# A change to a kernel

A Trainium2 kernel in raw Bass. Each change is traced through the code before it is run; then its result is given, and at the end why.

## The inputs

From the reference program:

~~~python
D_MODEL = 1024
BATCH = 1
SEQ = 256
DEPTH = 2
HEAD_DIM = 64
SB_HEADS = 8
DIFF_HEADS = 4
SB_WIDTH = SB_HEADS * HEAD_DIM
DIFF_QK_WIDTH = DIFF_HEADS * 2 * HEAD_DIM
DIFF_VDIM = 2 * HEAD_DIM
DIFF_WIDTH = DIFF_HEADS * DIFF_VDIM
MIX_WIDTH = SB_WIDTH + DIFF_WIDTH
QKV_WIDTH = 3 * SB_WIDTH + 2 * DIFF_QK_WIDTH + DIFF_WIDTH
SPLITS = [SB_WIDTH, 2 * SB_WIDTH, 3 * SB_WIDTH,
          3 * SB_WIDTH + DIFF_QK_WIDTH, 3 * SB_WIDTH + 2 * DIFF_QK_WIDTH]
Q_BLOCK = 128
N_BUCKETS = 32
MAX_DISTANCE = 128
D_FF_DENSE = 2816
N_EXPERTS = 8
TOP_K = 2
D_FF_EXPERT = 3584
MOE_BLOCK = 128
N_DENSE = (DEPTH + 1) // 2
N_MOE = DEPTH // 2
NORM_EPS = 1e-6
kernel_name = "hybrid_stickbreak_diffattn_moe"
_drawn_inputs = setup_inputs
def setup_inputs(seed: int = 0) -> dict:
    key = jax.random.key(seed)
    ks = jax.random.split(key, 24)
    f32 = jnp.float32
    nrm = lambda k, shape, s: jax.random.normal(k, shape, f32) * s
    gain = lambda k, shape: 1.0 + 0.02 * jax.random.normal(k, shape, f32)
    return {
        "x": jax.random.normal(ks[0], (BATCH, SEQ, D_MODEL), f32),
        "w_in": nrm(ks[1], (DEPTH, D_MODEL, QKV_WIDTH), D_MODEL ** -0.5),
        "w_out": nrm(ks[2], (DEPTH, MIX_WIDTH, D_MODEL), MIX_WIDTH ** -0.5),
        "attn_norm": gain(ks[3], (DEPTH, D_MODEL)),
        "ffn_norm": gain(ks[4], (DEPTH, D_MODEL)),
        "sb_out_norm": gain(ks[5], (DEPTH, HEAD_DIM)),
        "diff_subln": gain(ks[6], (DEPTH, DIFF_VDIM)),
        "lambda_q1": nrm(ks[7], (DEPTH, HEAD_DIM), 0.1),
        "lambda_k1": nrm(ks[8], (DEPTH, HEAD_DIM), 0.1),
        "lambda_q2": nrm(ks[9], (DEPTH, HEAD_DIM), 0.1),
        "lambda_k2": nrm(ks[10], (DEPTH, HEAD_DIM), 0.1),
        "rel_bias": nrm(ks[11], (N_BUCKETS, DIFF_HEADS), 0.5),
        "dense_w_gate": nrm(ks[12], (N_DENSE, D_MODEL, D_FF_DENSE), D_MODEL ** -0.5),
        "dense_w_up": nrm(ks[13], (N_DENSE, D_MODEL, D_FF_DENSE), D_MODEL ** -0.5),
        "dense_w_down": nrm(ks[14], (N_DENSE, D_FF_DENSE, D_MODEL), D_FF_DENSE ** -0.5),
        "router_w": nrm(ks[15], (N_MOE, D_MODEL, N_EXPERTS), D_MODEL ** -0.5),
        "expert_w_gate": nrm(ks[16], (N_MOE, N_EXPERTS, D_MODEL, D_FF_EXPERT), D_MODEL ** -0.5),
        "expert_w_up": nrm(ks[17], (N_MOE, N_EXPERTS, D_MODEL, D_FF_EXPERT), D_MODEL ** -0.5),
        "expert_w_down": nrm(ks[18], (N_MOE, N_EXPERTS, D_FF_EXPERT, D_MODEL), D_FF_EXPERT ** -0.5),
        "final_norm": gain(ks[19], (D_MODEL,)),
    }
def setup_inputs(seed=0):
    import zlib
    import numpy as np
    out = dict(_drawn_inputs(seed))
    spreads = {}
    factors = {'lambda_q2': 3.016, 'final_norm': 2.843}
    for name, (base, spread) in spreads.items():
        noise = np.random.default_rng([zlib.crc32(name.encode()), seed]).standard_normal(out[name].shape)
        drawn = base * np.exp(spread * noise) if base else spread * noise
        out[name] = __import__('jax').numpy.asarray(drawn.astype(out[name].dtype))
    for name, factor in factors.items():
        out[name] = (out[name] * factor).astype(out[name].dtype)
    return out
~~~

## The kernel

This version passes the check below. Parts that the changes do not touch are left out, as marked.

~~~python
from contextlib import ExitStack
import math
import numpy as np
import concourse.bass as bass
from concourse import mybir
F32 = mybir.dt.float32
F32R = mybir.dt.float32r
BF16 = mybir.dt.bfloat16
I32 = mybir.dt.int32
ALU = mybir.AluOpType
ACT = mybir.ActivationFunctionType
AX = mybir.AxisListType
P = 128
D = 1024
S = 256
TT = S // P
# ... lines 17 to 22 left out
FE = 3584
NE = 8
EPS = 1e-6
CH = 512
# ... lines 27 to 34 left out
E_CH = FE // CH
PROJ = 12
WOUT = 4
DENSE_GU = 4 * D_FULL + 2
# ... lines 39 to 46 left out
NOT_CHOSEN = 1000.0
# ... lines 48 to 51 left out
C_ID, C_NTRI, C_NONE, C_TRIS, C_ONE, C_IOTA = (P * i for i in range(6))
C_REV = 6 * P
C_E = C_REV + NE
C_LE = C_E + NE
# ... lines 56 to 89 left out
def build(nc, x, w_in, w_out, attn_norm, ffn_norm, sb_out_norm, diff_subln, lambda_q1, lambda_k1,
          lambda_q2, lambda_k2, rel_bias, dense_w_gate, dense_w_up, dense_w_down, router_w,
          expert_w_gate, expert_w_up, expert_w_down, final_norm, consts, out):
    with ExitStack() as ctx:
        def sb(name, shape, dt=F32, stack=ctx):
            return stack.enter_context(nc.sbuf_tensor(name, shape, dt))
        def sem(name):
            return ctx.enter_context(nc.semaphore(name))
# ... lines 98 to 101 left out
        hn = sb("hn", [P, TT, D])
# ... lines 103 to 113 left out
        ps = ctx.enter_context(nc.psum_tensor("ps", [P, 8, 512], F32))
# ... lines 115 to 117 left out
        with ExitStack() as phase:
# ... lines 119 to 136 left out
            with ExitStack() as early:
                lam_in = sb("lam_in", [P, 4, DEPTH, HD], F32, early)
                lam_pr = sb("lam_pr", [P, 2, DEPTH, HD], F32, early)
                lam_s = sb("lam_s", [P, 2, DEPTH], F32, early)
                lam_e = sb("lam_e", [P, 2, DEPTH], F32, early)
                lam_d = sb("lam_d", [P, DEPTH], F32, early)
                bkt = sb("bkt", [N_BUCKETS + 1, 384 + DF_HEADS], F32, early)
                vrow = sb("vrow", [DF_HEADS, 384], F32, early)
                flip = sb("flip", [P, P], F32, early)
            att = sp_("att", [P, 2, 2, ZW])
            wd = sp_("wd", [P, 2, S])
        with ExitStack() as phase:
            hT_hi = sb("hT_hi", [P, FT, S], F32R, phase)
            hT_lo = sb("hT_lo", [P, FT, S], F32R, phase)
            zero = sb("zero", [P, D], F32, phase)
        until_experts.close()
        with ExitStack() as phase:
            def se(name, shape, dt=F32):
                return sb(name, shape, dt, phase)
            xe_hi = se("xe_hi", [P, KT, P], F32R)
            xe_lo = se("xe_lo", [P, KT, P], F32R)
            with ExitStack() as first_block:
                rows3 = sb("rows3", [P, 3, TT, D], BF16, first_block)
                rest = sb("rest", [P, TT, D], F32, first_block)
            y_of = se("y_of", [P, 2, TT, D])
            ye_hi = se("ye_hi", [P, D], F32R)
            with ExitStack() as router:
                rT = sb("rT", [P, KT, S], F32, router)
            xrow = se("xrow", [P, D])
            yrow = se("yrow", [P, D])
# ... lines 167 to 174 stand in the diff
            rw = se("rw", [P, KT, NE])
            lgT = se("lgT", [NE, S])
            lg = se("lg", [P, TT, NE])
# ... lines 178 to 186 stand in the diff
            counts = se("counts", [P, 2, P], BF16)
            gg1, gg = se("gg1", [P, TT, NE]), se("gg", [P, TT, NE])
            pm1, posm0, posm = se("pm1", [P, TT, NE]), se("posm0", [P, TT, NE]), se("posm", [P, TT, NE])
            cnt = se("cnt", [P, NE])
            nb1, nb2, nbe = se("nb1", [P, NE]), se("nb2", [P, NE]), se("nbe", [P, NE])
# ... lines 192 to 209 left out
        x_rows = nc.dram_tensor("x_rows", (MAX_BLOCKS * P, D), F32, kind="Internal").ap()
        y_rows = nc.dram_tensor("y_rows", (MAX_BLOCKS * P, D), F32, kind="Internal").ap()
# ... lines 212 to 217 left out
        iota = cst[:, C_IOTA:C_IOTA + P]
        raw_in = [sem(f"raw_in{i}") for i in range(RAW)]
        hi_ready, lo_ready, piece_used = sem("hi_ready"), sem("lo_ready"), sem("piece_used")
        x_in = [sem("x_in0"), sem("x_in1")]
        cst_in, small_in, lam_ld, bkt_in = (sem(n) for n in ("cst_in", "small_in", "lam_ld", "bkt_in"))
        ident_in = sem("ident_in")
        rw_in = sem("rw_in")
        gain_first, gain_in = sem("gain_first"), sem("gain_in")
        x_done, tile0_done = [sem("x_done0"), sem("x_done1")], sem("tile0_done")
        eps_done, row_rstd_done = sem("eps_done"), sem("row_rstd_done")
        row_ss_done = sem("row_ss_done")
        ss_done, head_sums, head_rstd_done, sb_rows = (sem(n) for n in ("ss_done", "head_sums", "head_rstd_done", "sb_rows"))
        rows_done = [sem("rows_done0"), sem("rows_done1")]
        t_done, t_hi, t_lo = sem("t_done"), sem("t_hi"), sem("t_lo")
        proj_saved, proj_saved2 = sem("proj_saved"), sem("proj_saved2")
        z_done, absz_done, ln_done, sp_done, spm_done, tri_done, a_done, am_done, pv_done = (
            sem(n) for n in ("z_done", "absz_done", "ln_done", "sp_done", "spm_done", "tri_done", "a_done", "am_done", "pv_done"))
        z0_done, zd0_done, v_df_saved = sem("z0_done"), sem("zd0_done"), sem("v_df_saved")
        sbo_saved = sem("sbo_saved")
        zd_done, mx_done, e_done, w_done, wt_done, wt_saved, pvd_done = (
            sem(n) for n in ("zd_done", "mx_done", "e_done", "w_done", "wt_done", "wt_saved", "pvd_done"))
        lam_sum, lam_exp = sem("lam_sum"), sem("lam_exp")
        vrow_mm, vrow_done, scratch_done, bias_in = sem("vrow_mm"), sem("vrow_done"), sem("scratch_done"), sem("bias_in")
        bias_mm, bias_done = sem("bias_mm"), sem("bias_done")
        silu_done, hid_done, hT_hi_done, hT_lo_done = (
            sem(n) for n in ("silu_done", "hid_done", "hT_hi_done", "hT_lo_done"))
        rT_done, lg_done, gap_done, ge_done, chosen_done, pos_done, tab_done = (
            sem(n) for n in ("rT_done", "lg_done", "gap_done", "ge_done", "chosen_done", "pos_done", "tab_done"))
        lgT_done, lgT_saved = sem("lgT_done"), sem("lgT_saved")
        part_done, rest_done = sem("part_done"), sem("rest_done")
        ga_done, ga_hi, ga_lo = sem("ga_done"), sem("ga_hi"), sem("ga_lo")
        esilu_done, ehid_done, et_done, eh_hi, eh_lo = (
            sem(n) for n in ("esilu_done", "ehid_done", "et_done", "eh_hi", "eh_lo"))
        y_hi, y_lo = sem("y_hi"), sem("y_lo")
        sc_done = [sem("sc_done0"), sem("sc_done1")]
        hot_t, hot_saved, hot_ready, last_hot = (sem(n) for n in ("hot_t", "hot_saved", "hot_ready", "last_hot"))
        zero_set, zeroed, dest_done, x_sent, xrow_in = (
            sem(n) for n in ("zero_set", "zeroed", "dest_done", "x_sent", "xrow_in"))
        y_saved, y_sent, row_done, row_kept = (sem(n) for n in ("y_saved", "y_sent", "row_done", "row_kept"))
        y_got = [[sem(f"y_got{i}{t}") for t in range(TT)] for i in range(2)]
        out_rows, out_sent = sem("out_rows"), sem("out_sent")
        dve_chain, act_chain = sem("dve_chain"), sem("act_chain")
# ... lines 260 to 267 left out
        def halves(view, col):
            return [view[:, 4 * h:4 * h + 4, col:col + CH] for h in range(2)]
        sources = []
        for l in range(DEPTH):
            for u in range(PROJ // 2):
                sources += halves(win_v[l], u * CH)
            per_unit = [halves(wout_v[l], u * CH) for u in range(WOUT // 2)]
# ... lines 275 to 291 left out
        AT = {k: i for i, k in enumerate(ORDER)}
# ... lines 293 to 302 left out
        def split_lo(dve, n, b=None):
            dve.wait_ge(hi_ready, nth(n + 1, b))
            nc.vector.tensor_tensor(w_lo[:, n % SPL, :], raw[:, n % RAW, :],
                                    w_hi[:, n % SPL, :].bitcast(F32), ALU.subtract).then_inc(lo_ready, 1)
        block = ctx.enter_context(nc.Block())
        @block.sync
        def _(sp):
# ... lines 310 to 363 left out
            load_block(final, bass.ds(sp.value_load(ebi[0:1, bass.ds(final, 1)], min_val=0, max_val=NE - 1), 1),
                       last_block=True)
            for t in range(TT):
                sp.wait_ge(out_rows, t + 1)
                sp.dma_start(out[0, t * P:t * P + P, :], hn[:, t, :]).then_inc(out_sent, 16)
            sp.wait_ge(out_sent, 16 * TT)
        @block.gpsimd
        def _(pool):
            norms = [attn_norm[0], ffn_norm[0], attn_norm[1], ffn_norm[1], final_norm]
            def load_gain(m):
                pool.wait_ge(rows_done[1], [None, 1, 3, 4, 6][m])
# ... lines 375 to 379 left out
            def causal(tile, parity):
                for h in range(2):
                    v = tile[:, parity, h].rearrange("p (a q) -> p a q", q=P)[:, 0:3:2, :]
                    last = nc.gpsimd.affine_select(out=v, in_=v, compare_op=ALU.is_gt, fill=0.0, base=0,
                                                   pattern=[[0, 2], [1, P]], channel_multiplier=-1)
                return last
            for l in range(DEPTH):
# ... lines 387 to 396 left out
                for t in range(TT):
                    h = hn[:, t, 0:HALF].rearrange("p (h d) -> p h d", d=HD)
                    nc.gpsimd.tensor_tensor(h, h, g_sb[:, l, :].unsqueeze(1).to_broadcast([P, SB_HEADS, HD]),
                                            ALU.mult).then_inc(sb_rows, 1)
                if l == 0:
                    load_gain(2)
                    nc.gpsimd.memset(zero[:], 0.0).then_inc(zero_set, 1)
                    load_gain(3)
            pool.wait_ge(piece_used, MOE0)
            pool.dma_start(rw[:], router_w[0].rearrange("(k p) e -> p k e", p=P)).then_inc(rw_in, 16)
            for t in range(TT):
                pool.wait_ge(rows_done[t], 6)
                nc.gpsimd.tensor_copy(rows3[:, 0, t], hn[:, t]).then_inc(part_done, 1)
            pool.wait_ge(part_done, TT + 1)
            nc.gpsimd.tensor_tensor(rows3[:, 2], rest[:], rows3[:, 1], ALU.subtract).then_inc(rest_done, 1)
            load_gain(4)
            pool.wait_ge(zeroed, 32 * MAX_BLOCKS)
            pool.wait_ge(dest_done, 1)
            for i in range(2):
                for t in range(TT):
                    pool.indirect_dma_start(x_rows, bass.IndirectOffsetOnAxis(ap=dest_i[:, i, t:t + 1], axis=0),
                                            hn[:, t, :], None).then_inc(x_sent, 16)
# ... lines 419 to 422 left out
            nc.gpsimd.tensor_tensor(row_at[:], dest[:], inside[:], ALU.mult).then_inc(row_kept, 1)
# ... lines 424 to 431 left out
        def _(pe):
            def mm3(o, s_hi, s_lo, m_hi, m_lo, start, stop):
                pe.matmul(o, s_hi, m_hi, start=start, stop=False, skip_group_check=True)
                pe.matmul(o, s_hi, m_lo, start=False, stop=False, skip_group_check=True)
                return pe.matmul(o, s_lo, m_hi, start=False, stop=stop, skip_group_check=True)
# ... lines 437 to 439 left out
            def columns_out(n, bank, half, k_tiles=4, width=CH):
                hi, lo = piece(n)
# ... lines 442 to 449 left out
            def rows_out(n, bank, half, ends=False):
                hi, lo = piece(n)
# ... lines 452 to 460 left out
            def turn_rows(r, banks=range(4)):
                for t in range(TT):
                    if len(banks) == 4:
                        pe.wait_ge(rows_done[t], r + 1)
# ... lines 465 to 471 left out
            for l in range(DEPTH):
# ... lines 473 to 491 left out
                def add_stays(g):
                    pe.wait_ge(spm_done, PAIRS * l + g + 1)
                    for m in range(2):
                        bank = ps[:, (4, 2)[g % 2] + m, :]
                        pe.matmul(bank[:, 0:ZW], neg_tri, spl[:, g % 2, m, :], start=False, stop=False, skip_group_check=True)
                        last = pe.matmul(bank[:, P:S], neg_one, spl[:, g % 2, m, S:ZW], start=False, stop=True,
                                         skip_group_check=True)
# ... lines 499 to 593 left out
                for t in range(TT):
                    pe.wait_ge(rows_done[t], 3 * l + 2)
# ... lines 596 to 600 left out
                if l == 0:
# ... lines 602 to 616 left out
                    for i in range(DENSE_DN):
                        hi, lo = piece(PROJ + WOUT + DENSE_GU + i)
                        if i % 2 == 0:
                            pe.wait_ge(hT_lo_done, i // 2 + 1)
                        for t in range(TT):
                            for f in range(2):
                                ff = 2 * i + f
                                for c in range(2):
                                    at = f * D + c * CH
                                    last = mm3(ps[:, 2 * t + c, :], hT_hi[:, ff, t * P:t * P + P], hT_lo[:, ff, t * P:t * P + P],
                                               hi[:, at:at + CH], lo[:, at:at + CH], start=(ff == 0), stop=(ff == FT - 1))
# ... lines 628 to 632 left out
                pe.wait_ge(rT_done, k // 2 + 1)
                last = pe.matmul(ps[0:NE, 0, 0:S], rw[:, k, :], rT[:, k, :], start=(k == 0), stop=(k == KT - 1))
            last.then_inc(lgT_done, 1)
            pe.wait_ge(lgT_saved, 1)
            for t in range(TT):
                last = pe.transpose(ps[:, 2, t * NE:t * NE + NE], lgT[:, t * P:t * P + P], ident[0:NE, 0:NE])
            last.then_inc(lg_done, 1)
            pe.wait_ge(chosen_done, 1)
            pe.matmul(ps[:, 1, 0:NE], counts[:, 0, :], chosen[:, 0, :], start=True, stop=True, skip_group_check=True)
            pe.matmul(ps[:, 1, NE:2 * NE], counts[:, 0, :], chosen[:, 1, :], start=True, stop=False, skip_group_check=True)
            pe.matmul(ps[:, 1, NE:2 * NE], counts[:, 1, :], chosen[:, 0, :], start=False, stop=True, skip_group_check=True)
            pe.matmul(ps[:, 1, 2 * NE:3 * NE], counts[:, 1, :], chosen[:, 0, :], start=True, stop=False, skip_group_check=True)
            pe.matmul(ps[:, 1, 2 * NE:3 * NE], counts[:, 1, :], chosen[:, 1, :], start=False, stop=True,
                      skip_group_check=True).then_inc(pos_done, 1)
            def turn_gathered(b):
                pe.wait_ge(xrow_in, b * 16 + 16)
                for j in range(2):
                    for q in range(4):
                        k = 4 * j + q
                        last = pe.transpose(ps[:, 1 + 2 * j, q * P:q * P + P], xrow[:, k * P:k * P + P], ident)
                    last.then_inc(ga_done, 1)
            def gather():
                pe.wait_ge(hot_ready, 1)
                for j in range(2):
                    for q in range(4):
                        k = 4 * j + q
                        for t in range(TT):
                            for part in range(3):
                                last = pe.matmul(ps[:, 1 + 2 * j, q * P:q * P + P], rows3[:, part, t, k * P:k * P + P],
                                                 onehot[:, t, :], start=(t == 0 and part == 0), stop=(t == 1 and part == 2),
                                                 skip_group_check=True)
                    last.then_inc(ga_done, 1)
            def scatter(t, bank=6):
                for c in range(2):
                    for part in (ye_hi, ye_lo):
                        last = pe.matmul(ps[:, bank + c, :], onehotT[:, t, :], part[:, c * CH:c * CH + CH],
                                         start=(part is ye_hi), stop=(part is ye_lo), skip_group_check=True)
                last.then_inc(sc_done[t], 1)
            def expert_block(b, first, last_block=False):
                def expert_in(kind, c, half):
                    n = MOE0 + AT[(kind, c, half)]
                    hi, lo = piece(n, b)
# ... lines 675 to 677 left out
                    for k in range(4):
                        kk = 4 * half + k
                        last = mm3(ps[:, bank, :], xe_hi[:, kk, :], xe_lo[:, kk, :], hi[:, k * CH:k * CH + CH],
                                   lo[:, k * CH:k * CH + CH], start=(kk == 0), stop=(kk == KT - 1))
                    last.then_inc(piece_used, 1)
                def turn_hidden(c):
                    pe.wait_ge(ehid_done, b * E_CH + c + 1)
                    for f in range(4):
                        last = pe.transpose(ps[:, 7, f * P:f * P + P], hid[:, c % 2, f * P:f * P + P], ident)
                    last.then_inc(et_done, 1)
                def expert_down(c, half):
                    hi, lo = piece(MOE0 + AT[("down", c, half)], b)
                    if half == 0:
                        pe.wait_ge(eh_lo, b * E_CH + c + 1)
                    for f in range(2):
# ... lines 693 to 706 stand in the diff
                        for t in range(TT):
                            last = pe.transpose(ps[:, 6, t * P:t * P + P], hot32[:, t, :], ident)
                        last.then_inc(hot_t, 1)
                    if c == E_CH - 1 and not last_block:
                        turn_gathered(b)
                    if c < E_CH:
                        expert_in("up", c, 0)
                        expert_in("up", c, 1)
                    if c == 1 and not first:
# ... lines 716 to 721 stand in the diff
            expert_block(0, True)
            pe.wait_ge(tab_done, 1)
            final = pe.value_load(nbi[0:1, 0:1], min_val=3, max_val=MAX_BLOCKS - 1)
            with pe.Fori(1, final) as b:
                expert_block(b, False)
            expert_block(final, False, last_block=True)
            pe.wait_ge(y_lo, 1)
# ... lines 729 to 732 left out
        def _(act):
# ... lines 734 to 736 left out
            def link(ins):
                steps[0] += 1
                ins.then_inc(act_chain, 1)
                act.wait_ge(act_chain, steps[0])
            def copy(dst, src, scale=1.0):
                return nc.scalar.activation(dst, src, ACT.Copy, scale=scale)
            def both(banks):
                return banks.rearrange("p a s -> p (a s)")
# ... lines 745 to 747 left out
            def row_norms(m):
                for t in range(TT):
# ... lines 750 to 754 left out
                    nc.scalar.activation(hn[:, t, :], xs[:, t, :], ACT.Square, accum_out=row_ss[:, one]).then_inc(row_ss_done, 1)
                    act.wait_ge(row_ss_done, TT * m + t + 1)
                    inverse_root(row_rstd[:, one], row_ln[:, one], row_ss[:, one], D).then_inc(row_rstd_done, 1)
            def turned(r, banks=range(4)):
                for j in banks:
                    act.wait_ge(t_done, 4 * r + j + 1)
                    dst, done = (rT, rT_done) if r == 5 else (aT_hi, t_hi)
                    copy(both(dst[:, 2 * j:2 * j + 2, :]), ps[:, 4 + j, :]).then_inc(done, 1)
            nc.scalar.preload_act_table_set("natural_log_exp_and_others")
            for l in range(DEPTH):
# ... lines 765 to 787 left out
                copy(both(qk_sb[:, 0:4, :]), both(ps[:, 0:2, :]), HD ** -0.5).then_inc(proj_saved, 1)
# ... lines 789 to 796 left out
                copy(both(v_sb[:]), both(ps[:, 0:2, :])).then_inc(proj_saved, 1)
# ... lines 798 to 802 left out
                copy(both(qk_df[:, 0:4, :]), both(ps[:, 0:2, :]), HD ** -0.5).then_inc(proj_saved, 1)
# ... lines 804 to 807 left out
                copy(both(qk_df[:, 4:8, :]), both(ps[:, 0:2, :])).then_inc(proj_saved, 1)
# ... lines 809 to 822 left out
                nc.scalar.activation(sq, both(ps[:, 6:8, :]), ACT.Square).then_inc(ss_done, 1)
                for i in range(2, STEPS + 3):
# ... lines 825 to 829 left out
                    if j >= 0:
                        act.wait_ge(wt_done, STEPS * l + j + 1)
                        copy(wT[:, j % 2, 0:P * (j % 2 + 1)], ps[:, 2 + j % 2, 0:P * (j % 2 + 1)]).then_inc(wt_saved, 1)
# ... lines 833 to 837 left out
                nc.scalar.activation(sq, both(ps[:, 6:8, :]), ACT.Square).then_inc(ss_done, 1)
# ... lines 839 to 847 left out
                if l == 0:
                    for n in range(D_FULL + 1):
# ... lines 850 to 857 left out
                        width = D_REST * TT if last_chunk else 2 * CH
                        act.wait_ge(piece_used, min(g + 4, PROJ + WOUT + DENSE_GU))
                        h = hn[:, n % 2, 0:width]
                        nc.scalar.activation(h, both(ps[:, bank:bank + 2, :])[:, 0:width], ACT.Silu).then_inc(silu_done, 1)
                        if last_chunk:
                            split_hi(act, PROJ + WOUT + DENSE_GU + 2)
                        act.wait_ge(hid_done, n + 1)
                        copy(both(hT_hi[:, 4 * n:4 * n + width // S, :]), h).then_inc(hT_hi_done, 1)
                    for i in range(PROJ + WOUT + DENSE_GU + 3, LAYER1 + 2):
                        split_hi(act, i)
                    nc.scalar.preload_act_table_set("natural_log_exp_and_others")
            act.wait_ge(rest_done, 1)
            copy(rows3[:, 1], rest[:]).then_inc(part_done, 1)
            act.wait_ge(gap_done, 1)
            nc.scalar.activation(ed[:], dm[:], ACT.Exp).then_inc(ge_done, 1)
            nc.scalar.preload_act_table(ACT.Silu)
            def gathered(count):
                for j in range(2):
                    act.wait_ge(ga_done, (count - 1) * 2 + j + 1)
                    copy(both(xe_hi[:, 4 * j:4 * j + 4, :]), ps[:, 1 + 2 * j, :]).then_inc(ga_hi, 1)
            def output_hi(b):
                act.wait_ge(piece_used, nth(MOE0, b))
                copy(ye_hi[:], both(ps[:, 4:6, :])).then_inc(y_hi, 1)
            def output_rows(b):
                act.wait_ge(piece_used, nth(MOE0, b))
                copy(yrow[:], both(ps[:, 4:6, :])).then_inc(y_saved, 1)
            def expert_block(b, first, last_block=False):
# ... lines 885 to 890 left out
                for c in range(E_CH + 1):
                    if c < E_CH:
# ... lines 893 to 899 left out
                    if 2 <= c < E_CH:
                        hi_of("gate", c, 1)
                    if c < E_CH:
                        hi_of("up", c, 0)
# ... lines 904 to 917 stand in the diff
            final = act.value_load(nbi[0:1, 0:1], min_val=3, max_val=MAX_BLOCKS - 1)
            with act.Fori(1, final) as b:
                expert_block(b, False)
            expert_block(final, False, last_block=True)
# ... lines 922 to 926 left out
        def _(dve):
            steps = [0]
            def link(ins):
                steps[0] += 1
                ins.then_inc(dve_chain, 1)
                dve.wait_ge(dve_chain, steps[0])
            V = nc.vector
            def both(banks):
                return banks.rearrange("p a s -> p (a s)")
            def mean_square(v, sums, size):
                return V.tensor_scalar(v, sums, 1.0 / size, EPS, ALU.mult, ALU.add)
            def refine(fine, y, v, tmp):
                link(V.scalar_tensor_tensor(out=tmp, in0=y, scalar=-0.5, in1=y, op0=ALU.mult, op1=ALU.mult))
                link(V.tensor_tensor(fine, tmp, v, ALU.mult))
                link(V.scalar_tensor_tensor(out=fine, in0=fine, scalar=1.5, in1=y, op0=ALU.add, op1=ALU.mult))
            def normalise(m, t):
# ... lines 943 to 949 left out
                V.scalar_tensor_tensor(out=hn[:, t, :], in0=xs[:, t, :], scalar=row_fine[:, t:t + 1],
                                       in1=gain[:], op0=ALU.mult, op1=ALU.mult).then_inc(
                                           out_rows if m == 4 else rows_done[t], 1)
            def turned(r, banks=range(4)):
                for j in banks:
                    dve.wait_ge(t_hi, 4 * r + j + 1)
                    V.tensor_tensor(both(aT_lo[:, 2 * j:2 * j + 2, :]), ps[:, 4 + j, :],
                                    both(aT_hi[:, 2 * j:2 * j + 2, :]).bitcast(F32), ALU.subtract).then_inc(t_lo, 1)
            V.memset(eps[:], EPS).then_inc(eps_done, 1)
            for l in range(DEPTH):
# ... lines 960 to 973 left out
                def softplus(g):
                    dve.wait_ge(ln_done, PAIRS * l + g + 1)
                    bank = (4, 2)[g % 2]
                    V.scalar_tensor_tensor(out=spl[:, g % 2], in0=ps[:, bank:bank + 2, 0:ZW], scalar=0.0, in1=ab[:, g % 2],
                                           op0=ALU.max, op1=ALU.add).then_inc(sp_done, 1)
                if l == 0:
                    dve.wait_ge(lam_ld, 16 * 4)
                    link(V.tensor_tensor(lam_pr[:], lam_in[:, 0:2], lam_in[:, 2:4], ALU.mult))
                    V.tensor_reduce(lam_s[:], lam_pr[:], AX.X, ALU.add).then_inc(lam_sum, 1)
# ... lines 983 to 988 left out
                V.tensor_copy(both(qk_sb[:, 4:8, :]), both(ps[:, 2:4, :])).then_inc(proj_saved2, 1)
# ... lines 990 to 999 left out
                if l == 0:
                    dve.wait_ge(bias_mm, 1)
                    V.tensor_copy(bias[:].rearrange("p h k -> p (h k)"), both(ps[:, 6:8, :])).then_inc(bias_done, 1)
# ... lines 1003 to 1014 left out
                def scores(s):
# ... lines 1016 to 1021 left out
                    V.tensor_reduce(mx[:, s % 3, :], z, AX.X, ALU.max, negate=True).then_inc(mx_done, 1)
                def weigh(s):
# ... lines 1024 to 1030 left out
                    V.scalar_tensor_tensor(out=wd[:, s % 2, 0:n_k], in0=zb[:, s % 4, 1, 0:n_k], scalar=coef[:, s % 3, :],
                                           in1=zb[:, s % 4, 0, 0:n_k], op0=ALU.mult, op1=ALU.add).then_inc(w_done, 1)
# ... lines 1033 to 1038 left out
                V.tensor_copy(both(v_df[:]), both(ps[:, 0:2, :])).then_inc(v_df_saved, 1)
# ... lines 1040 to 1044 left out
                for i in range(2, STEPS + 2):
# ... lines 1046 to 1048 left out
                    if i == 2:
                        dve.wait_ge(ss_done, 2 * l + 1)
                        V.tensor_reduce(head_ss[:], sq.rearrange("p (a d) -> p a d", d=HD), AX.X, ALU.add).then_inc(head_sums, 1)
# ... lines 1052 to 1066 left out
                V.tensor_tensor(head_ss[:, 0:8], head_ss[:, 8:16], r0s[:].rearrange("p t h -> p (t h)"), ALU.mult).then_inc(head_sums, 1)
# ... lines 1068 to 1076 left out
                for t in range(TT):
                    V.tensor_tensor(rows(HALF, t, DF_HEADS), rows(HALF, t, DF_HEADS),
                                    g_df[:, l, :].unsqueeze(1).to_broadcast([P, DF_HEADS, 2 * HD]), ALU.mult).then_inc(rows_done[t], 1)
# ... lines 1080 to 1086 left out
                for t in range(TT):
# ... lines 1088 to 1092 left out
                    V.tensor_tensor(xv, xv, ps[:, 2 + t, :], ALU.add).then_inc(x_done[t], 1)
                for t in range(TT):
                    normalise(2 * l + 1, t)
                if l == 0:
# ... lines 1097 to 1099 left out
                    for n in range(D_FULL + 1):
# ... lines 1101 to 1108 left out
                        width = D_REST * TT if last_chunk else 2 * CH
                        dve.wait_ge(silu_done, n + 1)
                        h = hn[:, n % 2, 0:width]
                        V.tensor_tensor(h, h, both(ps[:, bank:bank + 2, :])[:, 0:width], ALU.mult).then_inc(hid_done, 1)
# ... lines 1113 to 1115 left out
                        V.tensor_tensor(both(hT_lo[:, 4 * n:4 * n + width // S, :]), h,
                                        both(hT_hi[:, 4 * n:4 * n + width // S, :]).bitcast(F32),
                                        ALU.subtract).then_inc(hT_lo_done, 1)
                    for i in range(PROJ + WOUT + DENSE_GU + 3, LAYER1 + 1):
                        split_lo(dve, i)
                    for t in range(TT):
                        if t == 0:
                            dve.wait_ge(tile0_done, 2)
                        else:
                            dve.wait_ge(piece_used, LAYER1)
                        V.tensor_tensor(xs[:, t, :], xs[:, t, :], both(ps[:, 2 * t:2 * t + 2, :]), ALU.add).then_inc(x_done[t], 1)
                    for t in range(TT):
                        normalise(2, t)
            V.tensor_copy(counts[:].rearrange("p a k -> p (a k)"), cst[:, C_TRIS:C_TRIS + 2 * P])
            split_lo(dve, MOE0 + 1)
            dve.wait_ge(part_done, TT)
            V.tensor_tensor(rest[:], hn[:], rows3[:, 0], ALU.subtract).then_inc(rest_done, 1)
            def row(a, width=NE):
                return cst[:, a:a + width]
            def over_e(a):
                return a.unsqueeze(2).to_broadcast([P, TT, NE])
# ... lines 1137 to 1162 stand in the diff
                link(V.tensor_scalar(dn[:], ed[:], 1.0, None, ALU.add))
                link(V.reciprocal(g1[:], dn[:]))
                link(V.tensor_tensor(g2[:], ed[:], g1[:], ALU.mult))
                link(V.tensor_tensor(gg1[:], oh1[:], over_e(g1[:]), ALU.mult))
                link(V.tensor_tensor(gg[:], oh2[:], over_e(g2[:]), ALU.mult))
                link(V.tensor_tensor(gg[:], gg[:], gg1[:], ALU.add))
                link(V.tensor_scalar(nb1[:], cnt[:], 0.0, None, ALU.is_gt))
                link(V.memset(nb1[:, 0:1], 1.0))
                link(V.tensor_scalar(nb2[:], cnt[:], float(P), None, ALU.is_gt))
                link(V.tensor_tensor(nbe[:], nb1[:], nb2[:], ALU.add))
            def block_list():
                link(V.tensor_tensor(le8[:], cst[:, C_LE:C_LE + NE * NE].rearrange("p (j e) -> p j e", e=NE),
                                     nbe[:].unsqueeze(1).to_broadcast([P, NE, NE]), ALU.mult))
                link(V.tensor_reduce(ends[:], le8[:], AX.X, ALU.add))
                ends_b = ends[:].unsqueeze(1).to_broadcast([P, TAB, NE])
                link(V.tensor_tensor(cmpb[:], ends_b, row(C_B, TAB).unsqueeze(2).to_broadcast([P, TAB, NE]), ALU.is_le))
                link(V.tensor_reduce(eb[:], cmpb[:], AX.X, ALU.add))
                link(V.tensor_tensor(stb[:], cmpb[:], ends_b, ALU.mult))
                link(V.tensor_reduce(start[:], stb[:], AX.X, ALU.max))
                link(V.tensor_tensor(local[:], row(C_B, TAB), start[:], ALU.subtract))
                link(V.tensor_tensor(cm[:], row(C_E).unsqueeze(1).to_broadcast([P, TAB, NE]),
                                     eb[:].unsqueeze(2).to_broadcast([P, TAB, NE]), ALU.is_equal))
                link(V.tensor_scalar(ebi[:], eb[:], float(NE - 1), None, ALU.min))
                V.tensor_scalar(nbi[:], ends[:, NE - 1:NE], -1.0, None, ALU.add).then_inc(tab_done, 1)
            def destinations():
                link(V.tensor_tensor(first_row[:], ends[:], nbe[:], ALU.subtract))
# ... lines 1189 to 1194 left out
            def rows_before_last():
# ... lines 1196 to 1198 left out
                V.tensor_tensor(g_in[:, 1], g2[:], inside[:, 1], ALU.mult).then_inc(row_done, 1)
# ... lines 1200 to 1210 left out
            def gathered(halves_before):
                for j in range(2):
                    dve.wait_ge(ga_hi, halves_before + j + 1)
                    V.tensor_tensor(both(xe_lo[:, 4 * j:4 * j + 4, :]), ps[:, 1 + 2 * j, :],
                                    both(xe_hi[:, 4 * j:4 * j + 4, :]).bitcast(F32), ALU.subtract).then_inc(ga_lo, 1)
            def output_lo():
                dve.wait_ge(y_hi, 1)
                V.tensor_tensor(ye_lo[:], both(ps[:, 4:6, :]), ye_hi[:].bitcast(F32), ALU.subtract).then_inc(y_lo, 1)
            def add_back(b, t, bank=6):
                dve.wait_ge(sc_done[t], 1)
                return V.scalar_tensor_tensor(out=xs[:, t, :], in0=both(ps[:, bank:bank + 2, :]),
                                              scalar=gate[:, t, bass.ds(b - 1, 1)], in1=xs[:, t, :], op0=ALU.mult, op1=ALU.add)
            def expert_block(b, first, last_block=False):
# ... lines 1224 to 1226 left out
                for c in range(E_CH + 1):
                    if c < E_CH:
# ... lines 1229 to 1231 left out
                    if c > 0:
                        dve.wait_ge(esilu_done, b * E_CH + c)
                        V.tensor_tensor(hid[:, (c - 1) % 2, :], sil[:, (c - 1) % 2, :], ps[:, 2 + (c - 1) % 2, :],
                                        ALU.mult).then_inc(ehid_done, 1)
                    if 2 <= c < E_CH:
                        lo_of("gate", c, 1)
                    if c < E_CH:
                        lo_of("up", c, 0)
# ... lines 1240 to 1250 stand in the diff
                        last.then_inc(last_hot, 1)
                    if c == 2 and last_block:
                        dve.wait_ge(hot_t, 1)
                        V.tensor_copy(onehotT[:].rearrange("p t s -> p (t s)"), ps[:, 6, 0:TT * P]).then_inc(hot_saved, 1)
# ... lines 1255 to 1264 left out
                    if last_block and c in (4, 5):
                        for t in range(TT):
                            add_rows(c - 4, t)
                    if 0 < c < E_CH:
# ... lines 1269 to 1274 stand in the diff
            final = dve.value_load(nbi[0:1, 0:1], min_val=3, max_val=MAX_BLOCKS - 1)
            with dve.Fori(1, final) as b:
                expert_block(b, False)
            expert_block(final, False, last_block=True)
# ... lines 1279 to 1287 left out
def kernel(**inputs):
# ... lines 1289 to 1294 left out
    out = nc.dram_tensor("out_x", (1, S, D), F32, kind="ExternalOutput").ap()
# ... lines 1296 to 1298 left out
~~~

## The check

Each version is built for the chip and then run in the instruction-level simulator with its race detector on. The run must end, and the outputs must be finite and agree with the reference within bounds. A version can fail by a data race, a semaphore race, a deadlock, NaN or inf, wrong values, a read of memory that it has not written, or a refusal by the build. The simulator fills memory that was never written with NaN and refuses most reads of bytes that still belong to an earlier tile.

## Change 1, to the kernel above

~~~diff
--- before.py
+++ after.py
@@ -167,8 +167,8 @@
             onehot = se("onehot", [P, TT, P], BF16)
             hot32 = se("hot32", [P, TT, P])
             onehotT = se("onehotT", [P, TT, P], F32R)
-            he_hi = se("he_hi", [P, 4, P], F32R)
-            he_lo = se("he_lo", [P, 4, P], F32R)
+            he_hi = se("he_hi", [P, 2, 4, P], F32R)
+            he_lo = se("he_lo", [P, 2, 4, P], F32R)
             ye_lo = se("ye_lo", [P, D], F32R)
             sil = se("sil", [P, 2, CH])
             hid = se("hid", [P, 2, CH])
@@ -178,9 +178,8 @@
             lg2 = se("lg2", [P, TT, NE])
             m1 = se("m1", [P, TT])
             m2 = se("m2", [P, TT])
-            eq1, rk1, oh1 = se("eq1", [P, TT, NE]), se("rk1", [P, TT, NE]), se("oh1", [P, TT, NE])
-            eq2, rk2, oh2 = se("eq2", [P, TT, NE]), se("rk2", [P, TT, NE]), se("oh2", [P, TT, NE])
-            r1, r2 = se("r1", [P, TT]), se("r2", [P, TT])
+            ahead = se("ahead", [P, TT, NE, 2, NE])
+            rank, taken, oh1, oh2 = (se(n, [P, TT, NE]) for n in ("rank", "taken", "oh1", "oh2"))
             dm, ed, dn = se("dm", [P, TT]), se("ed", [P, TT]), se("dn", [P, TT])
             g1, g2 = se("g1", [P, TT]), se("g2", [P, TT])
             chosen = se("chosen", [P, TT, NE], BF16)
@@ -693,14 +692,14 @@
                         ff = 2 * half + f
                         for o in range(2):
                             at = f * D + o * CH
-                            last = mm3(ps[:, 4 + o, :], he_hi[:, ff, :], he_lo[:, ff, :], hi[:, at:at + CH], lo[:, at:at + CH],
+                            last = mm3(ps[:, 4 + o, :], he_hi[:, c % 2, ff, :], he_lo[:, c % 2, ff, :], hi[:, at:at + CH], lo[:, at:at + CH],
                                        start=(c == 0 and ff == 0), stop=(c == E_CH - 1 and ff == 3))
                     last.then_inc(piece_used, 1)
                 for c in range(E_CH + 1):
                     if c < E_CH:
                         expert_in("gate", c, 0)
                         expert_in("gate", c, 1)
-                    if c > 0:
+                    if 0 < c < E_CH:
                         turn_hidden(c - 1)
                     if c == 2 and last_block:
                         pe.wait_ge(last_hot, 1)
@@ -716,6 +715,8 @@
                         pe.wait_ge(y_saved, b)
                     if c > 0:
                         expert_down(c - 1, 0)
+                        if c == E_CH - 1:
+                            turn_hidden(c)
                         expert_down(c - 1, 1)
             pe.wait_ge(rest_done, 2)
             gather()
@@ -904,14 +905,14 @@
                         hi_of("up", c, 1)
                     else:
                         hi_of("down", c - 1, 0)
-                        if not last_block:
-                            gathered(b + 2)
                     if c > 0:
                         act.wait_ge(et_done, b * E_CH + c)
-                        copy(both(he_hi[:]), ps[:, 7, :]).then_inc(eh_hi, 1)
+                        copy(both(he_hi[:, (c - 1) % 2]), ps[:, 7, :]).then_inc(eh_hi, 1)
                         if c < E_CH:
                             hi_of("down", c - 1, 0)
                         hi_of("down", c - 1, 1)
+                    if c == E_CH and not last_block:
+                        gathered(b + 2)
             gathered(1)
             expert_block(0, True)
             act.wait_ge(tab_done, 1)
@@ -1137,26 +1138,33 @@
             dve.wait_ge(lgT_done, 1)
             V.tensor_copy(lgT[:], ps[0:NE, 0, 0:S]).then_inc(lgT_saved, 1)
             dve.wait_ge(lg_done, 1)
-            link(V.tensor_copy(lg[:].rearrange("p t e -> p (t e)"), ps[:, 2, 0:TT * NE]))
-            rev = row(C_REV).unsqueeze(1).to_broadcast([P, TT, NE])
-            for lgs, m, eq, rk, r, oh in ((lg, m1, eq1, rk1, r1, oh1), (lg2, m2, eq2, rk2, r2, oh2)):
-                link(V.tensor_reduce(m[:], lgs[:], AX.X, ALU.max))
-                link(V.tensor_tensor(eq[:], lgs[:], over_e(m[:]), ALU.is_equal))
-                link(V.tensor_tensor(rk[:], eq[:], rev, ALU.mult))
-                link(V.tensor_reduce(r[:], rk[:], AX.X, ALU.max))
-                link(V.tensor_tensor(oh[:], rk[:], over_e(r[:]), ALU.is_equal))
-                if lgs is lg:
-                    link(V.scalar_tensor_tensor(out=lg2[:], in0=oh1[:], scalar=-3.0e38, in1=lg[:], op0=ALU.mult, op1=ALU.add))
-            V.tensor_tensor(chosen[:], oh1[:], oh2[:], ALU.add).then_inc(chosen_done, 1)
+            logits = ps[:, 2, 0:TT * NE].rearrange("p (t e) -> p t e", e=NE)
+            others = logits.unsqueeze(2).to_broadcast([P, TT, NE, NE])
+            own = logits.unsqueeze(3).to_broadcast([P, TT, NE, NE])
+            V.tensor_tensor(ahead[:, :, :, 0, :], others, own, ALU.is_gt)
+            link(V.tensor_tensor(ahead[:, :, :, 1, :], others, own, ALU.is_equal))
+            upto = row(C_LE, NE * NE).rearrange("p (j e) -> p j e", e=NE)
+            link(V.tensor_tensor(ahead[:, :, :, 1, :], ahead[:, :, :, 1, :],
+                                 upto.unsqueeze(1).to_broadcast([P, TT, NE, NE]), ALU.mult))
+            link(V.tensor_reduce(rank[:], ahead[:].rearrange("p t e a j -> p t e (a j)"), AX.X, ALU.add))
+            V.tensor_scalar(chosen[:], rank[:], 2.0, None, ALU.is_le).then_inc(chosen_done, 1)
+            V.tensor_scalar(taken[:], rank[:], 2.0, None, ALU.is_le)
+            V.tensor_scalar(oh1[:], rank[:], 1.0, None, ALU.is_equal)
+            V.tensor_scalar(oh2[:], rank[:], 2.0, None, ALU.is_equal)
+            link(V.tensor_copy(lg[:], logits))
+            V.tensor_reduce(m1[:], lg[:], AX.X, ALU.max)
+            link(V.tensor_tensor(lg2[:], lg[:], oh2[:], ALU.mult))
+            link(V.tensor_reduce(m2[:], lg2[:], AX.X, ALU.add))
             V.tensor_tensor(dm[:], m2[:], m1[:], ALU.subtract).then_inc(gap_done, 1)
             dve.wait_ge(pos_done, 1)
+            for t in range(TT):
+                last = V.tensor_scalar(onehot[:, t, :], iota, ps[:, 1, t * NE:t * NE + 1], taken[:, t, 0:1],
+                                       ALU.is_equal, ALU.mult)
+            last.then_inc(hot_ready, 1)
             link(V.tensor_scalar(posm0[:].rearrange("p t e -> p (t e)"), ps[:, 1, 0:TT * NE], NOT_CHOSEN, None, ALU.add))
             link(V.tensor_tensor(pm1[:], posm0[:], chosen[:], ALU.mult))
             link(V.tensor_scalar(posm[:], pm1[:], -NOT_CHOSEN, None, ALU.add))
             link(V.tensor_copy(cnt[:], ps[:, 1, TT * NE:TT * NE + NE]))
-            for t in range(TT):
-                last = V.tensor_scalar(onehot[:, t, :], iota, posm[:, t, 0:1], None, ALU.is_equal)
-            last.then_inc(hot_ready, 1)
             split_lo(dve, MOE0 + 2)
             def gates():
                 dve.wait_ge(ge_done, 1)
@@ -1240,11 +1248,10 @@
                         lo_of("up", c, 1)
                     else:
                         lo_of("down", c - 1, 0)
-                        if not last_block:
-                            gathered(b * 2 + 2)
                     if c > 0:
                         dve.wait_ge(eh_hi, b * E_CH + c)
-                        V.tensor_tensor(both(he_lo[:]), ps[:, 7, :], both(he_hi[:]).bitcast(F32), ALU.subtract).then_inc(eh_lo, 1)
+                        V.tensor_tensor(both(he_lo[:, (c - 1) % 2]), ps[:, 7, :], both(he_hi[:, (c - 1) % 2]).bitcast(F32),
+                                        ALU.subtract).then_inc(eh_lo, 1)
                     if c == 0 and last_block:
                         for t in range(TT):
                             last = V.tensor_scalar(hot32[:, t, :], iota, sel[:, t, bass.ds(b, 1)], None, ALU.is_equal)
@@ -1269,6 +1276,8 @@
                         lo_of("down", c - 1, 0)
                     if c > 0:
                         lo_of("down", c - 1, 1)
+                    if c == E_CH and not last_block:
+                        gathered(b * 2 + 2)
             gathered(0)
             expert_block(0, True)
             dve.wait_ge(tab_done, 1)
~~~

### Trace

1. The hunks in order.
   - Allocations: `he_hi`/`he_lo` become `[P, 2, 4, P]`. `eq1`, `rk1`, `eq2`, `rk2`, `r1`, `r2` go; `ahead`, `rank`, `taken` arrive.
   - PE `expert_down`: indexes `he_*` with `c % 2`. `turn_hidden(c - 1)` now runs only for `0 < c < E_CH`.
   - PE loop: at `c == E_CH - 1`, `turn_hidden(c)` stands between the two down halves (bank 7, `ehid_done`, `et_done`).
   - ACT: the `he_hi` copy takes a slot; `gathered(b + 2)` moves to the end of trip 7 (banks 1 and 3, `ga_done`, `ga_hi`).
   - DVE router: top-2 by rank, read from PSUM bank 2; `chosen_done`, `gap_done`; `onehot` and `hot_ready` move ahead of `posm0`, `pm1`, `posm`, `cnt` (bank 1).
   - DVE expert block: `he_lo` takes a slot; `gathered(b * 2 + 2)` moves to the end of trip 7.

2. Space. Each `he_*` grows from 4*128*4 = 2048 to 4096 bytes per partition, +4096 in all. `ahead` is 2*8*2*8*4 = 1024 bytes; `rank` and `taken` take 64 each. Four 64-byte tiles and two 8-byte tiles leave. Growth is about 4.9 KB, and the other allocations are partly left out, so no total can be formed.

3. Hidden chunks, with `E_CH` = 3584/512 = 7. Trip c = 1: PE turns chunk 0 into bank 7, ACT and DVE fill slot 0, and `expert_down(0, ..)` reads slot 0. Trip 3: chunk 2, slot 0 again; PE has issued both down halves of chunk 0 before `turn_hidden(2)`, and the ACT copy waits for `et_done`. The Trainium skill's TensorE page has matmuls complete in program order, so slot 0 is free by then.

4. Trip 6 on PE: turn 5, down(5, 0), turn 6, down(5, 1). Can turn 6 overwrite bank 7 while DVE still reads chunk 5? `expert_down(5, 0)` first waits `eh_lo` for b*7+6, and that increment belongs to the DVE subtraction reading bank 7. The ACT read precedes it through `eh_hi`. Chunk 6 goes to slot 0 while down(5, 1) reads slot 1. That double buffering covers the interleaving.

5. Does turn 6 deadlock? It waits `ehid_done` b*7+7. DVE increments it at the top of trip 7, after `esilu_done` b*7+7 and before `lo_of("down", 6, ..)`. At the end of trip 6 DVE's `lo_of("down", 5, 1)` depends on ACT's `hi_of("down", 5, 1)`, which follows `et_done` b*7+6, already given by turn 5. The place of ACT's Silu lies in left-out lines 893-899. Nothing printed closes a cycle. Counts of `et_done` stay 7 per block: turns 0 to 5 in trips 1 to 6, plus turn 6.

6. Moved `gathered`. PE's `turn_gathered(b)` at trip 6 fills banks 1 and 3; chunk 6 uses an even parity (DVE reads bank `2 + 0` = 2 for up). ACT rewrites `xe_hi` only after `et_done` b*7+7, which PE issues after the last `expert_in("up", 6, 1)`. DVE then waits `ga_hi`, so the previous `xe` contents are no longer needed. Block 0 uses `gathered(2)`, waiting `ga_done` 3 and 4, after the first gather gave 1 and 2. The numbers agree.

7. Rank arithmetic. `C_LE` viewed as (j, e) gave `ends[j]` as a sum over e <= j, so inner <= outer. In `ahead`, `others` varies inside and `own` outside. Rank is therefore the number greater plus the number equal with index at most its own, itself included: 1 for the first, 2 for the second, lower index first on ties. `oh1`, `oh2` and `chosen` match that meaning. `m1` is the maximum and `m2` the sum of logits times `oh2`.

8. Orders inside the router. The unlinked `ahead[..., 0, :]` write precedes a linked instruction on the same engine, and the Trainium skill's PSUM page calls the VectorE queue strict FIFO; the loops that put one `then_inc` on their last instruction rely on the same completion order. `oh2` is followed by the linked `lg` copy before it is read, and `m1` by two linked instructions before `dm`. Patterns are three free dims, e.g. `others` with steps 8, 0, 1. Bank 2 is rewritten by PE only in expert work, after `hot_ready`.

9. Operands of `V.tensor_tensor(ahead[:, :, :, 0, :], others, own, ALU.is_gt)`: both tensor inputs are views of `ps[:, 2, ...]`. The Trainium skill's PSUM page says a VectorE instruction may take at most one PSUM tensor input, and that the second is read as zeros with no error. On chip the ranks would then be wrong. Whether the builder refuses this or the simulator models it is not shown. The `is_equal` line has the same shape. This is a real fault of uncertain detection. The PSUM scalar in `onehot` is a pointer scalar, which the same page exempts.

10. The moved `hot_ready`. Who rewrites bank 1 next? DVE now issues, in order: two `onehot` instructions reading `ps[:, 1, 0]` and `ps[:, 1, 8]`; `last.then_inc(hot_ready, 1)`; then `posm0` from `ps[:, 1, 0:16]`, linked; `pm1`; `posm`; then `cnt` from `ps[:, 1, 16:24]`.
    PE after `pos_done` does only `pe.wait_ge(rest_done, 2)`, then `gather()`: `pe.wait_ge(hot_ready, 1)` and matmuls to `ps[:, 1 + 2 * j, q * P:q * P + P]`. For j = 0, q = 0 that is bank 1, columns 0 to 127, with `start=True`.

11. Could something else hold PE back? `rest_done` 2 comes from Pool's `rows3[:, 2]` subtraction, which depends on `part_done` TT+1 and never on `posm0` or `cnt`. The `hot_ready` increment covers only instructions up to the second `onehot`. Before the change it followed the linked `cnt` copy, so it covered both reads. Now columns 0 to 23 are written by TensorE while VectorE still has two reads of them outstanding, with three chained instructions before the second. `cnt` feeds `nb1`, `nb2` and the block table. No wait orders the pair, and they share a bank and all four quadrants, which the PSUM page names a collision.

12. Weighing. The bank 1 pair is unordered on every schedule, and the race detector meets it at the first gather, before any output exists. The double PSUM input would show as a build refusal or as wrong values if modelled; the skill page reports it as silent. Expert-block changes close. The forecast is a data race between PE's gather into bank 1 and DVE's `posm0`/`cnt` reads.

Verdict before the run: it fails with a data race (chance of passing: 4 in 100).

### Result

The version was refused by the build.

~~~text
AssertionError: tensor_tensor: in0 and in1 cannot both be in PSUM; an instruction reads at most one non-scalar input from PSUM (copy one to SBUF first)
  line 1305, in kernel: build(nc, *args, out)
  line 927, in build: @block.vector
  line 1144, in _: V.tensor_tensor(ahead[:, :, :, 0, :], others, own, ALU.is_gt)
~~~

## Trying a fix

Step 9 found it: at line 1144 `others` and `own`, in0 and in1, both view PSUM bank 2; `is_equal` repeats that. `lg` must be copied first, then `oh2` linked for `lg2`. Step 11's bank 1 race also needs `posm0` and `cnt` before `hot_ready`.

~~~diff
--- before.py
+++ after.py
@@ -1139,5 +1139,6 @@
             V.tensor_copy(lgT[:], ps[0:NE, 0, 0:S]).then_inc(lgT_saved, 1)
             dve.wait_ge(lg_done, 1)
-            logits = ps[:, 2, 0:TT * NE].rearrange("p (t e) -> p t e", e=NE)
+            link(V.tensor_copy(lg[:].rearrange("p t e -> p (t e)"), ps[:, 2, 0:TT * NE]))
+            logits = lg[:]
             others = logits.unsqueeze(2).to_broadcast([P, TT, NE, NE])
             own = logits.unsqueeze(3).to_broadcast([P, TT, NE, NE])
@@ -1151,6 +1152,5 @@
             V.tensor_scalar(taken[:], rank[:], 2.0, None, ALU.is_le)
             V.tensor_scalar(oh1[:], rank[:], 1.0, None, ALU.is_equal)
-            V.tensor_scalar(oh2[:], rank[:], 2.0, None, ALU.is_equal)
-            link(V.tensor_copy(lg[:], logits))
+            link(V.tensor_scalar(oh2[:], rank[:], 2.0, None, ALU.is_equal))
             V.tensor_reduce(m1[:], lg[:], AX.X, ALU.max)
             link(V.tensor_tensor(lg2[:], lg[:], oh2[:], ALU.mult))
@@ -1158,12 +1158,12 @@
             V.tensor_tensor(dm[:], m2[:], m1[:], ALU.subtract).then_inc(gap_done, 1)
             dve.wait_ge(pos_done, 1)
+            link(V.tensor_scalar(posm0[:].rearrange("p t e -> p (t e)"), ps[:, 1, 0:TT * NE], NOT_CHOSEN, None, ALU.add))
+            link(V.tensor_copy(cnt[:], ps[:, 1, TT * NE:TT * NE + NE]))
             for t in range(TT):
                 last = V.tensor_scalar(onehot[:, t, :], iota, ps[:, 1, t * NE:t * NE + 1], taken[:, t, 0:1],
                                        ALU.is_equal, ALU.mult)
             last.then_inc(hot_ready, 1)
-            link(V.tensor_scalar(posm0[:].rearrange("p t e -> p (t e)"), ps[:, 1, 0:TT * NE], NOT_CHOSEN, None, ALU.add))
             link(V.tensor_tensor(pm1[:], posm0[:], chosen[:], ALU.mult))
             link(V.tensor_scalar(posm[:], pm1[:], -NOT_CHOSEN, None, ALU.add))
-            link(V.tensor_copy(cnt[:], ps[:, 1, TT * NE:TT * NE + NE]))
             split_lo(dve, MOE0 + 2)
             def gates():
~~~

Both comparisons now read only SBUF, after the linked `lg` copy. Both `oh2` and `lg` are complete before `lg2`, and every DVE read of bank 1 in the router precedes `hot_ready`. No tile is added, and the refused build had already passed the allocations. The remaining risk lies in the PSUM pointer scalar of `onehot`, the broadcast patterns and the unprinted expert-block lines; the printed orders there close, so a pass is likely. Chance of passing: 83 in 100.

The patched version passed the check.

The run confirms that the patched version builds and passes the check; it was not run on a chip. The patch cures the fault: both comparisons really read SBUF. It gives up comparing straight from PSUM and the earliest `hot_ready`, since `posm0` and `cnt` come before `onehot` again; `pm1` and `posm` stay behind it. No run tested that reordering or the link on `oh2` alone.

## Why change 1 failed

The deciding rule is the Trainium skill's, on its PSUM page: a VectorE instruction takes at most one tensor input from PSUM. The build applies it while tracing the kernel, so no schedule enters. Before the change, the linked copy into `lg` came first and the comparisons read SBUF tiles. The unsafe order at bank 1 has its own rule: a signal that lets TensorE overwrite quadrants of a bank has to follow every VectorE read of their old values, unless another wait orders the two.

On a chip. The build refuses this version, so no program exists and nothing reaches a chip.

The trace in hindsight. Step 9 had the operands and the rule, then left open whether the builder refuses them, and step 12 ranked a run-time race above it. The printed facts favoured the other order: the operand spaces are fixed when the instruction is built, the check lists a refusal by the build, and such a refusal comes before any run. The page's "no error" describes the hardware and says nothing of the builder.

Step 12's claim that the race detector meets the bank 1 pair at the first gather is therefore false, and so is its forecast of a data race: this version never ran. The finding of steps 10 and 11 still holds by the printed waits, but no run showed that race. The patched version has those reads ahead of `hot_ready`.

Step 8 used a FIFO queue as proof of completion order. The Trainium skill's VectorE page warns that a read directly after the write on the same engine can be stale, and says that a semaphore or one intervening instruction removes it. The pairs named in step 8 each have a linked instruction between them, and the wait on it covers the earlier write, so its conclusion stands on that and not on the queue alone. The patched version links `oh2`, while `ahead[:, :, :, 0, :]` and `m1` stay unlinked and it passes.

To carry over. When a change replaces an SBUF copy with a view of PSUM, expand each alias down to its tensor and count the PSUM tensor inputs of every VectorE instruction that uses it. Rank an illegal operand, which the build can refuse, ahead of any race that needs a run.
